# A change to a kernel

A Trainium2 kernel in Tile. Each change is traced through the code before it is run; then its result is given, and at the end why.

## The inputs

From the reference program:

~~~python
D_MODEL = 2048
BATCH = 1
SEQ = 256
DEPTH = 1
M_HEADS = 8
M_QK_DIM = 128
M_V_DIM = 256
M_CHUNK = 64
CONV_K = 4
M_QK = M_HEADS * M_QK_DIM
M_V = M_HEADS * M_V_DIM
D_HEADS = 8
D_QK_DIM = 128
D_V_DIM = 2 * D_QK_DIM
D_Q = D_HEADS * 2 * D_QK_DIM
D_V = D_HEADS * D_V_DIM
Q_BLOCK = 128
D_FF = -(-8 * D_MODEL // 768) * 256
EPS = 1e-6
IN_SIZES = (M_QK, M_QK, M_V, M_V, M_HEADS, M_HEADS, D_Q, D_Q, D_V, D_MODEL, D_MODEL)
N_IN = sum(IN_SIZES)
kernel_name = "hybrid_mlstm_diffattn_gated_block"
_drawn_inputs = setup_inputs
def setup_inputs(seed: int = 0) -> dict:
    key = jax.random.key(seed)
    ks = jax.random.split(key, 24)
    nrm = lambda k, shape, s: jax.random.normal(k, shape, jnp.float32) * s
    L = DEPTH
    f_bias = jnp.linspace(3.0, 6.0, M_HEADS, dtype=jnp.float32)[None, :] + nrm(ks[6], (L, M_HEADS), 0.1)
    return {
        "x": nrm(ks[0], (BATCH, SEQ, D_MODEL), 1.0),
        "attn_norm_w": 1.0 + nrm(ks[1], (L, D_MODEL), 0.02),
        "w_in": nrm(ks[2], (L, D_MODEL, N_IN), D_MODEL ** -0.5),
        "conv_w": nrm(ks[3], (L, CONV_K, 2 * M_QK), CONV_K ** -0.5),
        "conv_b": nrm(ks[4], (L, 2 * M_QK), 0.01),
        "b_igate": nrm(ks[5], (L, M_HEADS), 0.1),
        "b_fgate": f_bias,
        "mlstm_norm_w": 1.0 + nrm(ks[7], (L, M_V), 0.02),
        "lambda_q1": nrm(ks[8], (L, D_QK_DIM), 0.1),
        "lambda_k1": nrm(ks[9], (L, D_QK_DIM), 0.1),
        "lambda_q2": nrm(ks[10], (L, D_QK_DIM), 0.1),
        "lambda_k2": nrm(ks[11], (L, D_QK_DIM), 0.1),
        "diff_norm_w": 1.0 + nrm(ks[12], (L, D_V), 0.02),
        "w_branch_m": nrm(ks[13], (L, M_V, D_MODEL), M_V ** -0.5),
        "w_branch_d": nrm(ks[14], (L, D_V, D_MODEL), D_V ** -0.5),
        "w_out": nrm(ks[15], (L, D_MODEL, D_MODEL), D_MODEL ** -0.5),
        "ffn_norm_w": 1.0 + nrm(ks[16], (L, D_MODEL), 0.02),
        "w_ffn_gate": nrm(ks[17], (L, D_MODEL, D_FF), D_MODEL ** -0.5),
        "w_ffn_up": nrm(ks[18], (L, D_MODEL, D_FF), D_MODEL ** -0.5),
        "w_ffn_down": nrm(ks[19], (L, D_FF, D_MODEL), D_FF ** -0.5),
        "final_norm_w": 1.0 + nrm(ks[20], (D_MODEL,), 0.02),
    }
def setup_inputs(seed=0):
    import zlib
    import numpy as np
    out = dict(_drawn_inputs(seed))
    spreads = {}
    factors = {'attn_norm_w': 2.947,
     'conv_b': 62.071,
     'b_igate': 200.0,
     'mlstm_norm_w': 81.374,
     'lambda_k1': 2.859,
     'diff_norm_w': 64.996,
     'ffn_norm_w': 12.69,
     'final_norm_w': 23.781}
    for name, (base, spread) in spreads.items():
        noise = np.random.default_rng([zlib.crc32(name.encode()), seed]).standard_normal(out[name].shape)
        drawn = base * np.exp(spread * noise) if base else spread * noise
        out[name] = __import__('jax').numpy.asarray(drawn.astype(out[name].dtype))
    for name, factor in factors.items():
        out[name] = (out[name] * factor).astype(out[name].dtype)
    return out
~~~

## The kernel

This version passes the check below. Parts that the changes do not touch are left out, as marked.

~~~python
# ... lines 1 to 4 stand in the diff
from concourse._compat import with_exitstack
from concourse.masks import make_identity
F32 = mybir.dt.float32
F32R = mybir.dt.float32r
I32 = mybir.dt.int32
AF = mybir.ActivationFunctionType
ALU = mybir.AluOpType
AX = mybir.AxisListType
P = 128
S = 256
TT = S // P
D = 2048
NK = D // P
NH = 8
DK = 128
DV = 256
DFF = 5632
CONV_K = 4
EPS = 1e-6
LAM_INIT = 0.8 - 0.6 * math.exp(-0.3 * 0)
NEG = -1.0e30
OFF_MQ, OFF_MK, OFF_MV, OFF_MO = 0, 1024, 2048, 4096
# ... lines 27 to 36 stand in the diff
)
N_WARM = (6, 2)
TURN = {"q0", "k0", "hm1", "hm2", "hm3", "dq", "dk", "hd3", "y", "x1", "x1last", "g", "glast4"}
@with_exitstack
def hybrid_block(ctx, tc, x, attn_norm_w, w_in, conv_w, conv_b, b_igate, b_fgate, mlstm_norm_w,
                 lambda_q1, lambda_k1, lambda_q2, lambda_k2, diff_norm_w, w_branch_m, w_branch_d,
                 w_out, ffn_norm_w, w_ffn_gate, w_ffn_up, w_ffn_down, final_norm_w, out):
    nc = tc.nc
    PS = bass.MemoryType.PSUM
    traced0 = len(nc.cur_bb.bb.instructions)
    cp = ctx.enter_context(tc.tile_pool(name="cp", bufs=1))
    wp = ctx.enter_context(tc.tile_pool(name="wp", bufs=5))
    c4p = ctx.enter_context(tc.tile_pool(name="c4p", bufs=N_C4))
# ... lines 50 to 69 stand in the diff
            return t
# ... lines 71 to 76 stand in the diff
            for t in list(self.active):
                if t[0] > 0:
                    t[0] -= 1
                    continue
                try:
                    t[0] = next(t[1]) or 0
                except StopIteration:
                    t[2] = True
                    self.active.remove(t)
                    for q in self.lanes.values():
                        if q and q[0] is t:
                            q.pop(0)
        def until(self, cond, what=""):
            while not cond():
# ... lines 91 to 102 stand in the diff
    def three(o, a, b, first, last):
        nc.tensor.matmul(o, lhsT=a[0], rhs=b[0], start=first, stop=False)
        nc.tensor.matmul(o, lhsT=a[0], rhs=b[1], start=False, stop=False)
# ... lines 106 to 112 stand in the diff
        if scale_col is None:
            h = hi[:, 2 * pr:2 * pr + 2]
            nc.scalar.copy(out=h, in_=ps)
            nc.vector.tensor_tensor(out=lo[:, 2 * pr:2 * pr + 2], in0=ps, in1=h.bitcast(F32),
                                    op=ALU.subtract)
        else:
            for j in range(2):
                k = 2 * pr + j
                nc.scalar.activation(out=hi[:, k], in_=ps[:, j], func=AF.Identity, scale=scale_col(4 * g + k))
            for j in range(2):
                k = 2 * pr + j
                nc.vector.scalar_tensor_tensor(out=lo[:, k], in0=ps[:, j], scalar=scale_col(4 * g + k),
                                               in1=hi[:, k].bitcast(F32), op0=ALU.mult, op1=ALU.subtract)
    def across_task(kind, tile, dst, g, scale_col=None, rate=2):
        if kind in TURN:
            yield from turn_task(tile, dst, g, scale_col, rate)
        else:
            yield from transpose_task(lambda tt, j: tile[:, tt, j * P:(j + 1) * P], dst, g, scale_col)
    def transpose_task(src, dst, g, scale_col=None):
        yield 2
        dst.alloc(g)
        transpose_half(src, dst, g, 0, scale_col)
        yield 2
        transpose_half(src, dst, g, 1, scale_col)
        dst.ready[g] = True
# ... lines 138 to 144 left out
                yield
    def turn_task(src, dst, g, scale_col=None, rate=2):
        yield 1
        y = c4([P, 4, 4, TT, 32], "turned")
        for tt in range(TT):
            nc.vector.transpose(out=y[:, :, :, tt].rearrange("p b k s -> p k b s"),
                                in_=src[:, tt].rearrange("p (k b f) -> p k b f", k=4, f=32))
# ... lines 152 to 162 stand in the diff
            def i(k, n):
                return t[:, :, TT * k:TT * (k + n)].rearrange("p a u s -> p u a s")
            def o(x, k, n):
                return x[:, k:k + n].rearrange("p k (t a s) -> p (k t) a s", t=TT, s=32)
            if scale_col is None:
                nc.scalar.copy(out=o(hi, k, 2), in_=i(k, 2))
                nc.vector.tensor_tensor(out=o(lo, k, 2), in0=i(k, 2), in1=o(hi, k, 2).bitcast(F32), op=ALU.subtract)
            else:
                for j in (k, k + 1):
                    nc.scalar.activation(out=o(z, j, 1), in_=i(j, 1), func=AF.Identity, scale=scale_col(4 * g + j))
                nc.scalar.copy(out=hi[:, k:k + 2], in_=z[:, k:k + 2])
                nc.vector.tensor_tensor(out=lo[:, k:k + 2], in0=z[:, k:k + 2], in1=hi[:, k:k + 2].bitcast(F32),
# ... lines 175 to 180 stand in the diff
        def __init__(self, xt, w, c0, kts, name, done, first_kt=0):
            self.xt, self.done, self.name, self.k0, self.c0, self.kts = xt, done, name, first_kt, c0, kts
# ... lines 183 to 193 stand in the diff
                for j in range(0, len(g), 2):
                    self.units.append((p, len(self.groups) - 1, j))
            p.units = list(range(p.unit0, len(self.units)))
        def load(self, hook=None):
# ... lines 198 to 213 stand in the diff
                if p.by_token:
                    hi, lo = c4([P, 2, 512], "wht", F32R), c4([P, 2, 512], "wlt", F32R)
                else:
                    hi = wp.tile([P, 2, 512], F32R, tag="wh", name=f"wh_{p.name}")
                    lo = wp.tile([P, 2, 512], F32R, tag="wl", name=f"wl_{p.name}")
                self.parts[self.nsplit] = (hi, lo)
            hi, lo = self.parts[self.nsplit]
            r = self.raw[gi][:, j + i:j + i + step]
            nc.scalar.copy(out=hi[:, i:i + step], in_=r)
            nc.vector.tensor_tensor(out=lo[:, i:i + step], in0=r, in1=hi[:, i:i + step].bitcast(F32),
                                    op=ALU.subtract)
            self.part += step
            if self.part == 2:
                self.part = 0
                self.nsplit += 1
                if j == 2:
                    del self.raw[gi]
                    self.load()
        def split_to(self, u):
            while self.nsplit <= min(u, len(self.units) - 1):
# ... lines 234 to 240 stand in the diff
            for u in p.units:
                _, gi, j = feed.units[u]
                kts = feed.groups[gi][1][j:j + 2]
                if p.ahead:
                    feed.split_to(u + p.ahead)
                for i, kt in enumerate(kts):
                    if kt in p.hooks:
                        p.hooks[kt]()
                    hi, lo = feed.parts[u]
                    g = (kt - p.k0) // 4
                    side.until(lambda: p.xt.ready[g], p.name)
                    b = (hi[:, i], lo[:, i])
                    if p is first and kt == 0:
                        for n, (xi, wi) in enumerate(((0, 0), (1, 0), (0, 1))):
                            for tt in tts:
                                nc.tensor.matmul(acc[tt], lhsT=p.xt.get(0, tt)[xi], rhs=b[wi], start=n == 0, stop=False)
                    else:
                        for tt in tts:
                            three(acc[tt], p.xt.get(kt - p.k0, tt), b, kt == p.kts[0], kt == p.kts[-1])
                    side.tick()
            if p.by_token:
                p.done(acc, tts[0])
        if not p.by_token:
            p.done(acc)
    def rsqrt(v, n, name):
# ... lines 266 to 271 left out
        nc.vector.tensor_scalar(out=y.bitcast(I32), in0=iv, scalar1=-1.0, scalar2=1597463007.0,
                                op0=ALU.mult, op1=ALU.add)
        for i in range(3):
# ... lines 275 to 281 left out
            nc.vector.scalar_tensor_tensor(out=y2, in0=t, scalar=1.5, in1=y, op0=ALU.add, op1=ALU.mult)
            y = y2
        return y
    def mean_sq(ss, n, parts, name):
        v = small([P, n], f"ms_{name}")
        nc.vector.tensor_reduce(out=v, in_=ss, axis=AX.X, op=ALU.add)
        v2 = small([P, n], f"ms2_{name}")
        nc.vector.tensor_scalar(out=v2, in0=v, scalar1=1.0 / parts, scalar2=EPS,
                                op0=ALU.mult, op1=ALU.add)
        return v2
    def square_sum(src, acc):
        junk = t2([P, 512], "junk")
        nc.scalar.activation(out=junk[:, 0:src.shape[-1]], in_=src, func=AF.Square, accum_out=acc)
    allk = list(range(NK))
    XT = Split(4, "xt")
# ... lines 297 to 300 left out
    def load_x(c, i, n):
        m = 512 // n
        t = c4([P, TT, m], f"x{c}")
        nc.sync.dma_start(out=t, in_=x_v[c][:, :, i * m:(i + 1) * m])
        xs.setdefault(c, []).append(t)
# ... lines 306 to 309 left out
    nwa = c4([80, P], "nwa")
    nwb = c4([64, P], "nwb")
    rows = lambda v: v.rearrange("(r c) -> r c", c=P)
    nc.scalar.dma_start(out=nwa[0:16, :], in_=rows(attn_norm_w[0]))
    wz = c4([P, P], "wz")
# ... lines 315 to 317 left out
    warm = small([P, 1], "warm", bufs=1)
    nc.scalar.activation(out=warm, in_=ident[:, 0:1], func=AF.Square)
    mask_st = cp.tile([P, S], F32, name="mask_st")
# ... lines 321 to 329 left out
    attn_col = lambda kt: nw[:, kt:kt + 1]
    ffn_col = lambda kt: nw[:, 16 + kt:17 + kt]
    mn_col = lambda kt: nw[:, 32 + kt:33 + kt]
    dn_col = lambda kt: nw[:, 48 + kt:49 + kt]
    cb_col = lambda ft: nw[:, 64 + ft:65 + ft]
    cw_col = lambda j, ft: cw[:, j * 16 + ft:j * 16 + ft + 1]
    ssx = small([P, TT, 8], "ssx", bufs=1)
    nc.vector.memset(ssx, 0.0)
    def warm_up(n):
        wps = accp.tile([P, 512], F32, tag="acc", name="ps_warm")
        for _ in range(n):
            nc.tensor.matmul(wps[:, 0:P], lhsT=wz, rhs=wz, start=True, stop=True)
    def xt_half(c, pr, step):
        if pr == 0:
            XT.alloc(c)
        for k in (2 * pr, 2 * pr + 1):
            ps = trp.tile([P, 512], F32, tag="tr", name="ps_x") if k % 2 == 0 else at()
            for tt in range(TT):
                nc.tensor.transpose(ps[:, tt * P:(tt + 1) * P], x_cols(c, k)[:, tt], ident)
            hi, sc = XT.hi[c][:, k], attn_col(4 * c + k)
# ... lines 350 to 354 left out
        XT.ready[c] = True
    def x_squares(c):
        for tt in range(TT):
# ... lines 358 to 360 left out
        def f():
            c, j = kt // 4, kt % 4
            if kt < 2:
                xt_half(0, kt, 1)
                if kt == 0:
                    warm_up(N_WARM[1])
            if c < 3 and j >= 2:
                xt_half(c + 1, j - 2, 2)
            if j == 1 and c > 0:
                x_squares(c - 1)
            if kt == 14:
                feed.split_to(first.unit0 + 8)
                x_squares(3)
                rs1.append(rsqrt(mean_sq(ssx, TT, D, "x"), TT, "x"))
                feed.split_to(first.unit0 + 9)
        return f
    params = []
    def param_task():
# ... lines 379 to 383 left out
        ps = trp.tile([P, 512], F32, tag="tr", name="ps_nw")
# ... lines 385 to 391 left out
        for tt in range(TT):
# ... lines 393 to 395 left out
        for tt in range(TT):
# ... lines 397 to 401 left out
        for tt in range(TT):
# ... lines 403 to 405 left out
    def gates_load():
        raw = c4([P, NK, 16], "wg_raw")
# ... lines 408 to 412 left out
    def gates_task():
        raw, bg = wg_raw
# ... lines 415 to 431 left out
        ps = at()
        for tt in range(TT):
# ... lines 434 to 437 left out
        ps = at()
        for kt in allk:
# ... lines 440 to 482 left out
    def conv_task(tok, ft0, dst):
# ... lines 484 to 487 left out
        if dst.name in TURN:
            t = c4([P, 4, S], "turned")
            yield from turn(tok, t)
        for pr in range(2):
            y = t2([P, 2, S], "cv")
            if dst.name in TURN:
                ps = t[:, 2 * pr:2 * pr + 2]
            else:
                ps = trp.tile([P, 2, S], F32, tag="tr", name="ps_cv")
# ... lines 497 to 519 left out
        dst.ready[0] = True
# ... lines 521 to 544 left out
        nc.scalar.copy(out=ph, in_=pt)
# ... lines 546 to 548 left out
        for tt in range(TT):
# ... lines 550 to 554 left out
        for tt, o in enumerate(os):
            nc.vector.tensor_scalar(out=dn[:, tt, 0:1], in0=o[:, DV:DV + 1], scalar1=-1.0, scalar2=None, op0=ALU.mult)
        for tt, o in enumerate(os):
# ... lines 558 to 560 left out
        for tt, o in enumerate(os):
# ... lines 562 to 564 left out
        for tt in range(TT):
# ... lines 566 to 582 left out
        while not (all(t[2] for t in ts) and g in so):
# ... lines 584 to 587 left out
        for tt in range(TT):
# ... lines 589 to 598 left out
    def conv_done(side_name, half):
        def f(acc):
            tok = tokens_of(acc, "cv")
            dst = Split(1, f"{side_name}{half}")
            qk[side_name] = dst
            side.push("conv", conv_task(tok, (0 if side_name == "q" else 8) + 4 * half, dst))
        return f
    def mv_done(g):
        def f(acc):
            hi = vap.tile([P, TT, 2, DV + 2], F32R, tag="va", name="vah")
            lo = vap.tile([P, TT, 2, DV + 2], F32R, tag="va", name="val")
            values_of(acc, hi, lo)
            for tt in range(TT):
                nc.gpsimd.tensor_copy(out=hi[:, tt, :, DV:DV + 2], in_=one0[:, 0])
                nc.gpsimd.tensor_copy(out=lo[:, tt, :, DV:DV + 2], in_=one0[:, 1])
            side.push("groups", mlstm_group(g, qk["q"], qk["k"], (hi, lo)))
        return f
    def mo_done(g):
        def f(acc):
            t = c4([P, TT, 512], "so")
            sigmoid_of(acc, t)
            so[g] = t
# ... lines 621 to 623 left out
        def f(acc):
            t = c4([P, TT, 512], name)
            sigmoid_of(acc, t)
            dst.append(t)
        return f
    def bm_done(c):
        def f(acc):
            for tt in range(TT):
                nc.vector.tensor_tensor(out=ys[c][:, tt], in0=acc[tt], in1=ys[c][:, tt], op=ALU.mult)
        return f
    nlam = cp.tile([P, 1], F32, name="nlam")
    def lambda_task():
        lamt = c4([P, 4, DK], "lamt")
        for i, l in enumerate((lambda_q1, lambda_k1, lambda_q2, lambda_k2)):
            nc.sync.dma_start(out=lamt[:, i], in_=l[0].partition_broadcast(P))
        yield 8
        lsum = small([P, 2], "lsum", bufs=1)
        for i in range(2):
            nc.vector.tensor_tensor(out=lamt[:, 2 * i], in0=lamt[:, 2 * i], in1=lamt[:, 2 * i + 1], op=ALU.mult)
            nc.vector.tensor_reduce(out=lsum[:, i:i + 1], in_=lamt[:, 2 * i], axis=AX.X, op=ALU.add)
        yield 1
        lexp = small([P, 2], "lexp", bufs=1)
        nc.scalar.activation(out=lexp, in_=lsum, func=AF.Exp)
        yield 1
        nc.vector.scalar_tensor_tensor(out=nlam, in0=lexp[:, 1:2], scalar=-LAM_INIT, in1=lexp[:, 0:1],
                                       op0=ALU.add, op1=ALU.subtract)
    SCL = DK ** -0.5
    hdT = Split(4, "hdT")
    def diff_head(j, q, k, dv, hd, ssq):
        prs, zss = [], []
        for tt in range(TT):
            n = P * (tt + 1)
            sc = atp.tile([P, 2, S], F32, tag="at", name="ps_at")
            pr = t2([P, 2, S], "pr")
            mx = small([P, 2], "mx")
            for c in range(2):
                three(sc[:, c, 0:n], parts_of(q, 2 * j + c, slice(tt * P, (tt + 1) * P)),
                      parts_of(k, 2 * j + c, slice(0, n)), True, True)
            if tt:
                nc.scalar.copy(out=pr[:, :, 0:P], in_=sc[:, :, 0:P])
            for c in range(2):
                nc.vector.tensor_tensor(out=pr[:, c, n - P:n], in0=sc[:, c, n - P:n], in1=mask_ts, op=ALU.add)
# ... lines 666 to 669 left out
            for c in range(2):
                nc.scalar.activation(out=pr[:, c, 0:n], in_=pr[:, c, 0:n], func=AF.Exp, scale=SCL,
                                     bias=mx[:, c:c + 1], accum_out=zs[:, c:c + 1])
            prs.append(pr)
            zss.append(zs)
        yield 1
        for tt in range(TT):
# ... lines 677 to 683 left out
            nc.vector.scalar_tensor_tensor(out=pr[:, 0, 0:n], in0=pr[:, 0, 0:n], scalar=rz[:, 0:1],
                                           in1=pr[:, 1, 0:n], op0=ALU.mult, op1=ALU.add)
            yield
        yield 4
        psa = trp.tile([P, 512], F32, tag="tr", name="ps_aT")
        for tt in range(TT):
# ... lines 690 to 692 left out
        ah = t2([P, 384], "ah", F32R)
        al = t2([P, 384], "al", F32R)
        nc.scalar.copy(out=ah, in_=psa[:, 0:384])
        nc.vector.tensor_tensor(out=al, in0=psa[:, 0:384], in1=ah.bitcast(F32), op=ALU.subtract)
        del prs
        yield 4
        for tt in range(TT):
            o = at()
            for sb in range(tt + 1):
                c = (tt + sb) * P
                three(o[:, 0:DV], (ah[:, c:c + P], al[:, c:c + P]), (dv[0][:, sb, j], dv[1][:, sb, j]),
                      sb == 0, sb == tt)
            nc.scalar.copy(out=hd[:, tt, j], in_=o[:, 0:DV])
            yield 1
            square_sum(hd[:, tt, j], ssq[:, 2 * tt + j:2 * tt + j + 1])
    def diff_group(g, q, k, dv):
        while not (q.ready[0] and k.ready[0]):
            yield
        hd = c4([P, TT, 2, DV], "hd")
        ssq = small([P, 4], "ssq")
        ts = []
        for j in range(2):
            ts.append(side.spawn(diff_head(j, q, k, dv, hd, ssq)))
            yield 2
        while not all(t[2] for t in ts):
# ... lines 718 to 721 left out
        for tt in range(TT):
# ... lines 723 to 726 left out
        side.push("across", across_task(f"hd{g}", hd.rearrange("p t h d -> p t (h d)"), hdT, g, dn_col))
    def feat_done(side_name):
        def f(acc):
            tok = tokens_of(acc, "dqk")
            dst = Split(1, f"d{side_name}")
            qk[side_name] = dst
            side.push("conv", across_task("d" + side_name, tok, dst, 0, rate=2))
        return f
    def dv_done(g):
        def f(acc):
            hi, lo = c4([P, TT, 2, DV], "dvh", F32R), c4([P, TT, 2, DV], "dvl", F32R)
            values_of(acc, hi, lo)
# ... lines 739 to 745 stand in the diff
    r2 = lambda tt: rs2[0][:, tt:tt + 1]
    def bd_done(c):
        def f(acc):
            s = sgd[c]
            for tt in range(TT):
                nc.vector.tensor_tensor(out=s[:, tt], in0=acc[tt], in1=s[:, tt], op=ALU.mult)
                nc.vector.tensor_tensor(out=s[:, tt], in0=ys[c][:, tt], in1=s[:, tt], op=ALU.add)
            ys[c] = None
            t = c4([P, TT, 512], f"x1_{c}")
            nc.sync.dma_start(out=t, in_=x_v[c])
            x1.append(t)
            side.push("tr", across_task("y" if c < 3 else "ylast", s, yT, c, None, 2 if c < 3 else 4))
        return f
    def wo_done(c):
        def f(acc):
            t = x1[c]
            for tt in range(TT):
                nc.vector.tensor_tensor(out=t[:, tt], in0=acc[tt], in1=t[:, tt], op=ALU.add)
            side.push("tr", across_task("x1" if c < 3 else "x1last", t, x1T, c, ffn_col, 2 if c < 3 else 4))
            side.push("sq", wo_squares(c))
        return f
    def wo_squares(c):
        yield 4
        for tt in range(TT):
            square_sum(x1[c][:, tt], ss1[:, tt, c:c + 1])
            yield
        if c == 3:
# ... lines 773 to 794 stand in the diff
        for i in range(2):
            t = c4([P, 2, 512], f"fw{i}")
            nc.sync.dma_start(out=t.rearrange("p a b -> p (a b)"),
                              in_=final_norm_w[1024 * i:1024 * (i + 1)].partition_broadcast(P))
            fw.append(t)
    def fd_done(c, last):
        def f(acc):
            for tt in range(TT):
                nc.vector.tensor_tensor(out=x1[c][:, tt], in0=acc[tt], in1=x1[c][:, tt], op=ALU.add)
# ... lines 804 to 809 stand in the diff
        yield 1
        for tt in range(TT):
            square_sum(x1[c][:, tt], ss2[:, tt, c:c + 1])
            yield
            weigh(c, tt)
            yield
        if c == 2:
            for tt in range(TT):
                s = small([P, 1], f"s3_{tt}", bufs=1)
                nc.vector.tensor_reduce(out=s, in_=ss2[:, tt, 0:3], axis=AX.X, op=ALU.add)
                nc.vector.tensor_scalar(out=s, in0=s, scalar1=1.0 / D, scalar2=EPS, op0=ALU.mult, op1=ALU.add)
                s3.append(s)
    s3 = []
    def final_done(acc, tt):
        t = x1[3][:, tt]
        side.until(lambda: len(s3) == TT)
        nc.vector.tensor_tensor(out=t, in0=acc[tt], in1=t, op=ALU.add)
        sq = small([P, 1], f"sq_{tt}", bufs=1)
        square_sum(t, sq)
        sd, v, hv, r0, h, r = (small([P, 1], f"f{i}") for i in range(6))
        nc.scalar.activation(out=sd, in_=sq, func=AF.Sqrt, scale=1.0 / D, bias=s3[tt])
        nc.vector.tensor_scalar(out=v, in0=sq, scalar1=1.0 / D, scalar2=s3[tt], op0=ALU.mult, op1=ALU.add)
# ... lines 832 to 834 left out
        nc.vector.scalar_tensor_tensor(out=r, in0=h, scalar=1.5, in1=r0, op0=ALU.add, op1=ALU.mult)
        for c in range(4):
            o = x1[c][:, tt]
            if c == 3:
                nc.vector.scalar_tensor_tensor(out=o, in0=o, scalar=r, in1=fw[1][:, 1], op0=ALU.mult, op1=ALU.mult)
            elif c == 2:
                nc.scalar.activation(out=o, in_=o, func=AF.Identity, scale=r)
# ... lines 842 to 845 left out
    prods = []
    def add(xt, wt, c0, kts, name, done, first_kt=0):
        p = Product(xt, wt, c0, kts, name, done, first_kt)
        prods.append(p)
        return p
    def add_named(name):
        kind, i = name[:2], int(name[2:])
        if kind in ("mq", "mk"):
            return add(XT, w, (OFF_MQ if kind == "mq" else OFF_MK) + 512 * i, allk, name, conv_done(kind[1], i))
        if kind == "bm":
            return add(hmT, w_branch_m[0], 512 * i, allk, name, bm_done(i))
        if kind == "bd":
            return add(hdT, w_branch_d[0], 512 * i, allk, name, bd_done(i))
# ... lines 859 to 862 left out
        }[kind]
        return add(XT, w, off + 512 * i, allk, name, done)
    for name in ORDER.split():
        add_named(name)
    first = prods[0]
    first.ahead, first.steps = 0, {0: 1, 4: 2, 8: 2}
    first.hooks = {kt: start_hook(kt) for kt in allk}
# ... lines 870 to 883 stand in the diff
    warm_up(N_WARM[0])
    for c in range(2):
        load_x(c, 0, 2)
        feed.load(lambda j: load_x(c, 1, 2) if j == 2 else None)
    load_x(2, 0, 1)
    feed.load()
    load_x(3, 0, 1)
    ps = trp.tile([P, 512], F32, tag="tr", name="ps_nwa")
    nc.tensor.transpose(ps[:, 0:16], nwa[0:16, :], ident[0:16, 0:16])
    nc.vector.tensor_copy(out=nw[:, 0:16], in_=ps[:, 0:16])
    one0 = cp.tile([P, 2, 2, 2], F32, name="one0")
    nc.gpsimd.memset(one0[:, 0], 1.0)
    nc.gpsimd.memset(one0[:, 1], 0.0)
    for p in prods:
        if p is first:
            side.push("param", param_task())
        if p.name == "mk0":
            gates_load()
# ... lines 902 to 908 stand in the diff
    for i in nc.cur_bb.bb.instructions[traced0:]:
        before = last_on.get(i.engine)
        if before is not None:
            tc.add_manual_dep(i, before.name,
                              mybir.DependencyInfo(mybir.DependencyClass.NoSync, mybir.DependencyReason.DATA),
                              reason="program order")
        last_on[i.engine] = i
_INS = ['x', 'attn_norm_w', 'w_in', 'conv_w', 'conv_b', 'b_igate', 'b_fgate', 'mlstm_norm_w',
        'lambda_q1', 'lambda_k1', 'lambda_q2', 'lambda_k2', 'diff_norm_w', 'w_branch_m', 'w_branch_d',
        'w_out', 'ffn_norm_w', 'w_ffn_gate', 'w_ffn_up', 'w_ffn_down', 'final_norm_w']
_OUTS = [((1, 256, 2048), 'float32')]
def kernel(**inputs):
    import numpy as _np
    import concourse.bacc as _bacc
    import concourse.tile as _tile
    from concourse import mybir as _mybir
    from concourse.bass_utils import run_bass_kernel_spmd as _run
    nc = _bacc.Bacc("TRN2", target_bir_lowering=False, num_devices=1)
    arrays, args = {}, []
    for name in _INS:
        a = _np.ascontiguousarray(inputs[name])
        arrays[f"in_{name}_dram"] = a
        args.append(nc.dram_tensor(f"in_{name}_dram", a.shape, _mybir.dt.from_np(a.dtype), kind="ExternalInput").ap())
    for i, (shape, dtype) in enumerate(_OUTS):
        dt = _mybir.dt.from_np(_np.dtype(dtype))
        args.append(nc.dram_tensor(f"out_{i}_dram", shape, dt, kind="ExternalOutput").ap())
# ... lines 935 to 937 left out
    got = tuple(r.results[0][f"out_{i}_dram"] for i in range(len(_OUTS)))
    return got[0]
~~~

## The check

Each version is built for the chip and then run in the instruction-level simulator with its race detector on. The run must end, and the outputs must be finite and agree with the reference within bounds. A version can fail by a data race, a semaphore race, a deadlock, NaN or inf, wrong values, a read of memory that it has not written, or a refusal by the build. The simulator fills memory that was never written with NaN and refuses most reads of bytes that still belong to an earlier tile. Tile gives a tile its slot at its first write; tiles of one tag take their slots in the order in which the code first writes them, while other ready work may be reordered; a deadlock over slots is found when the kernel is built.

## Change 1, to the kernel above

~~~diff
--- before.py
+++ after.py
@@ -1,4 +1,5 @@
 import math
+from contextlib import ExitStack
 import concourse.bass as bass
 import concourse.tile as tile
 from concourse import mybir
@@ -27,10 +28,11 @@
 OFF_MI = 6144
 OFF_DQ, OFF_DK, OFF_DV = 6160, 8208, 10256
 OFF_GM, OFF_GD = 12304, 14352
-N_C4 = 25
+N_C4 = 23
 N_T2 = 9
+N_RAW = 4
 AHEAD = 4
-TURN_WAIT = 6
+TURN_OUT, TURN_BACK = 4, 4
 ORDER = (
     "mq0 mk0 mo0 mo1 mv0 mv1 mq1 mk1 mo2 mo3 mv2 mv3 gm0 gm1 gm2 gm3 bm0 bm1 bm2 bm3 "
     "dq0 dk0 dv0 dq1 dk1 dv1 dq2 dk2 dv2 dq3 dk3 dv3 gd0 gd1 gd2 gd3 bd0 bd1 bd2 bd3"
@@ -50,20 +52,32 @@
     vap = ctx.enter_context(tc.tile_pool(name="vap", bufs=4))
     smp = ctx.enter_context(tc.tile_pool(name="smp", bufs=4))
     drp = ctx.enter_context(tc.tile_pool(name="drp", bufs=3, space=bass.MemoryType.DRAM))
-    accp = ctx.enter_context(tc.tile_pool(name="accp", bufs=4, space=PS))
-    trp = ctx.enter_context(tc.tile_pool(name="trp", bufs=2, space=PS))
-    atp = ctx.enter_context(tc.tile_pool(name="atp", bufs=2, space=PS))
+    banks = ExitStack()
+    ctx.enter_context(banks)
+    accp = banks.enter_context(tc.tile_pool(name="accp", bufs=4, space=PS))
+    trp = banks.enter_context(tc.tile_pool(name="trp", bufs=2, space=PS))
+    atp = banks.enter_context(tc.tile_pool(name="atp", bufs=2, space=PS))
+    late = []
     def c4(shape, name, dt=F32):
         return c4p.tile(shape, dt, tag="c4", name=name)
+    def c4v(shape, name, dt=F32):
+        return vap.tile(shape, dt, tag="va", name=name)
     def small(shape, name, dt=F32, bufs=4):
         return smp.tile(shape, dt, tag=name, name=name, bufs=bufs)
     def t2(shape, name, dt=F32):
         return smp.tile(shape, dt, tag="t2", name=name, bufs=N_T2)
     def at():
         return atp.tile([P, 512], F32, tag="at", name="ps_at")
+    def bank(name):
+        if late:
+            return late[0].tile([P, 512], F32, tag="bank", name=name)
+        return accp.tile([P, 512], F32, tag="acc", name=name)
+    def feed_forward_banks():
+        banks.close()
+        late.append(ctx.enter_context(tc.tile_pool(name="bankp", bufs=8, space=PS)))
     class Side:
         def __init__(self):
-            self.active, self.lanes = [], {}
+            self.active, self.lanes, self.n = [], {}, 0
         def spawn(self, gen):
             t = [0, gen, False]
             self.active.append(t)
@@ -71,6 +85,7 @@
         def push(self, lane, gen):
             self.lanes.setdefault(lane, []).append(gen)
         def tick(self):
+            self.n += 1
             for q in self.lanes.values():
                 if q and (not isinstance(q[0], list)):
                     q[0] = self.spawn(q[0])
@@ -91,12 +106,31 @@
                 self.tick()
     side = Side()
     class Split:
-        def __init__(self, n4, name):
+        def __init__(self, n4, name, sums=()):
             self.hi, self.lo, self.ready, self.name = [None] * n4, [None] * n4, [False] * n4, name
+            self.sums, self.shi, self.slo, self.get_tile = sums, {}, {}, c4
         def alloc(self, g):
-            self.hi[g] = c4([P, 4, S], f"{self.name}h{g}", F32R)
-            self.lo[g] = c4([P, 4, S], f"{self.name}l{g}", F32R)
+            self.hi[g] = self.get_tile([P, 4, S], f"{self.name}h{g}", F32R)
+            self.lo[g] = self.get_tile([P, 4, S], f"{self.name}l{g}", F32R)
             return self.hi[g], self.lo[g]
+        def add_up(self, g, block):
+            z = c4([P, 4, 2, P], "sums")
+            out = [z[:, i] if len(block(0, 0).shape) == 3 else z[:, i].rearrange("p j (a s) -> p j a s", s=32)
+                   for i in range(4)]
+            a11, a12, a21, a22 = (block(t, h) for t in range(2) for h in range(2))
+            for o, x, y, op in ((out[0], a12, a22, ALU.add), (out[1], a21, a22, ALU.subtract),
+                                (out[2], out[0], a21, ALU.subtract), (out[3], a11, out[2], ALU.subtract)):
+                nc.vector.tensor_tensor(out=o, in0=x, in1=y, op=op)
+            self.shi[g] = c4([P, 4, 2, P], f"{self.name}sh{g}", F32R)
+            self.slo[g] = c4([P, 4, 2, P], f"{self.name}sl{g}", F32R)
+            nc.scalar.copy(out=self.shi[g], in_=z)
+            nc.vector.tensor_tensor(out=self.slo[g], in0=z, in1=self.shi[g].bitcast(F32), op=ALU.subtract)
+        def quarter(self, g, what, j):
+            if what in ("a", "b", "c", "d"):
+                i = "abcd".index(what)
+                return self.shi[g][:, i, j], self.slo[g][:, i, j]
+            t, h = what
+            return self.get(4 * g + 2 * h + j, t)
         def get(self, kt, tt):
             sl = slice(tt * P, (tt + 1) * P)
             return self.hi[kt // 4][:, kt % 4, sl], self.lo[kt // 4][:, kt % 4, sl]
@@ -106,7 +140,10 @@
         nc.tensor.matmul(o, lhsT=a[1], rhs=b[0], start=False, stop=last)
     def transpose_half(src, dst, g, pr, scale_col=None):
         hi, lo = dst.hi[g], dst.lo[g]
-        ps = trp.tile([P, 2, S], F32, tag="tr", name="ps_tr")
+        if late:
+            ps = late[0].tile([P, 2, S], F32, tag="bank", name="ps_tr")
+        else:
+            ps = trp.tile([P, 2, S], F32, tag="tr", name="ps_tr")
         for j in range(2):
             for tt in range(TT):
                 nc.tensor.transpose(ps[:, j, tt * P:(tt + 1) * P], src(tt, 2 * pr + j), ident)
@@ -152,11 +189,13 @@
             yield
         d = drp.tile([4, 32, 4, 256], F32, tag="d", name="across")
         nc.gpsimd.dma_start(out=d.rearrange("a f b n -> (a f) (b n)"), in_=y.rearrange("p b k t s -> p (b k t s)"))
+        del y
+        yield TURN_OUT
         t = c4([P, 4, 4 * TT, 32], "across")
         for b in range(4):
             nc.gpsimd.dma_start(out=t[32 * b:32 * b + 32].rearrange("p a u s -> p a (u s)"),
                                 in_=d[:, :, b].rearrange("a f n -> f a n"))
-        yield TURN_WAIT
+        yield TURN_BACK
         hi, lo = dst.alloc(g)
         z = None if scale_col is None else c4([P, 4, S], "scaled")
         for k in range(0, 4, 2):
@@ -175,6 +214,12 @@
                                         op=ALU.subtract)
             if k == 0:
                 yield
+        if g in dst.sums:
+            yield
+            if z is None:
+                dst.add_up(g, lambda tt, h: t[:, :, 4 * h:4 * h + 4].rearrange("p a (j t) s -> p t j a s", t=TT)[:, tt])
+            else:
+                dst.add_up(g, lambda tt, h: z[:, 2 * h:2 * h + 2, tt * P:(tt + 1) * P])
         yield
         dst.ready[g] = True
     class Product:
@@ -183,11 +228,115 @@
             self.w = w.rearrange("(kt p) n -> p kt n", p=P)
             self.groups = [kts[i:i + 4] for i in range(0, len(kts), 4)]
             self.hooks, self.ahead, self.by_token, self.steps = {}, AHEAD, False, {}
+    SEVEN = (("P3", (0, 1), None, (0, 1)), ("P1", (0, 0), None, (0, 0)), ("P2", (1, 0), None, "d"),
+             ("P4", (1, 0), (1, 1), "a"), ("P5", (1, 1), (0, 1), "b"), ("P6", (0, 1), (1, 0), "c"),
+             ("P7", (0, 0), (0, 1), (1, 0)))
+    class Op:
+        def __init__(self, pair, chunk, raw, half, add, uses, frees):
+            self.pair, self.chunk, self.raw, self.half, self.add = pair, chunk, raw, half, add
+            self.uses, self.frees, self.added, self.parts = uses, frees, False, None
+        def sum_up(self):
+            if self.add and not self.added:
+                o, x = (feed.raw[g][:, 2 * h:2 * h + 2] for g, h in ((self.raw, self.half), self.add))
+                nc.vector.tensor_tensor(out=o, in0=o, in1=x, op=ALU.add)
+            self.added = True
+        def split(self):
+            self.sum_up()
+            r = feed.raw[self.raw][:, 2 * self.half:2 * self.half + 2]
+            hi = wp.tile([P, 2, 512], F32R, tag="wh", name=f"wh_{self.pair.name}")
+            lo = wp.tile([P, 2, 512], F32R, tag="wl", name=f"wl_{self.pair.name}")
+            nc.scalar.copy(out=hi, in_=r)
+            nxt = feed.units[feed.nsplit + 1:feed.nsplit + 2]
+            if nxt and isinstance(nxt[0], Op):
+                nxt[0].sum_up()
+            nc.vector.tensor_tensor(out=lo, in0=r, in1=hi.bitcast(F32), op=ALU.subtract)
+            self.parts = hi, lo
+            for g in self.frees:
+                del feed.raw[g]
+                feed.load()
+    class Pair:
+        def __init__(self, xt, wa, ca, wb, cb, chunks, sums, name, post, first_chunk=0):
+            self.xt, self.chunks, self.sums, self.name, self.post, self.g0 = xt, chunks, sums, name, post, first_chunk
+            self.cols = [(w.rearrange("(kt p) n -> p kt n", p=P), c) for w, c in ((wa, ca), (wb, cb))]
+            self.banks, self.finished, self.ahead = {}, {}, AHEAD
+        def plan(self, feed):
+            keys, sevens, plain = {}, [], []
+            for ch in self.chunks:
+                if ch in self.sums:
+                    for i, (bank_, (blk, h), add, x) in enumerate(SEVEN):
+                        frees = [(ch, 1)] if i == 5 else [(ch, 0)] if i == 6 else []
+                        sevens.append((ch, (ch, blk), h, add and ((ch, add[0]), add[1]), [(bank_, x)], frees))
+                else:
+                    for blk in range(2):
+                        for h in range(2):
+                            uses = [((("P1", "P7"), ("P2", "P8"))[blk][t], (t, h)) for t in range(TT)]
+                            plain.append((ch, (ch, blk), h, None, uses, [(ch, blk)] if h else []))
+            order = []
+            while sevens or plain:
+                order += [sevens.pop(0)] if sevens else []
+                order += [plain.pop(0)] if plain else []
+            self.ops = []
+            for ch, raw, h, add, uses, frees in order:
+                if raw not in keys:
+                    keys[raw] = len(feed.groups)
+                    feed.groups.append((self, raw))
+                self.ops.append(Op(self, ch, keys[raw], h, add and (keys[add[0]], add[1]), uses,
+                                   [keys[f] for f in frees]))
+            feed.units += self.ops
+            names = [b for op in self.ops for b, _ in op.uses]
+            self.left = {b: 2 * names.count(b) for b in names}
+        def source(self, raw):
+            ch, blk = raw
+            w_, c = self.cols[blk]
+            return w_[:, 4 * ch:4 * ch + 4, c:c + 512]
+        def run(self):
+            side.push("post", self.post(self))
+            u0 = feed.units.index(self.ops[0])
+            for n, op in enumerate(self.ops):
+                feed.split_to(u0 + n + self.ahead)
+                g = op.chunk - self.g0
+                side.until(lambda: self.xt.ready[g], self.name)
+                hi, lo = op.parts
+                for j in range(2):
+                    for b, x in op.uses:
+                        first = b not in self.banks
+                        if first:
+                            self.banks[b] = bank(f"acc_{self.name}_{b}")
+                        self.left[b] -= 1
+                        three(self.banks[b], self.xt.quarter(g, x, j), (hi[:, j], lo[:, j]), first, self.left[b] == 0)
+                        if self.left[b] == 0:
+                            self.finished[b] = side.n
+                    if len(op.uses) == 2 or j == 1:
+                        side.tick()
+        def after(self, b, ticks):
+            while b not in self.finished or side.n < self.finished[b] + ticks:
+                yield
+    def quarters(pair):
+        def op(o, i0, i1, op_):
+            nc.vector.tensor_tensor(out=o, in0=i0, in1=i1, op=op_)
+        ps = pair.banks
+        yield from pair.after("P3", 2)
+        s3, u, v, x = (t2([P, 512], f"q{i}") for i in range(4))
+        nc.scalar.copy(out=s3, in_=ps["P3"])
+        yield from pair.after("P6", 2)
+        op(u, s3, ps["P6"], ALU.subtract)
+        op(v, u, ps["P4"], ALU.add)
+        yield
+        op(x, v, ps["P5"], ALU.subtract)
+        op(u, ps["P5"], u, ALU.subtract)
+        for t, c, b, o, op_ in ((0, 0, "P1", s3, ALU.add), (1, 0, "P7", v, ALU.subtract),
+                                (0, 1, "P2", u, ALU.add), (1, 1, "P8", x, ALU.add)):
+            yield from pair.after(b, 2)
+            op(o, ps[b], o, op_)
+            yield t, c, o
     class Feed:
         def __init__(self):
             self.groups, self.units, self.nload, self.nsplit = [], [], 0, 0
             self.raw, self.parts, self.part = {}, {}, 0
         def add(self, p):
+            if isinstance(p, Pair):
+                p.plan(self)
+                return
             p.unit0 = len(self.units)
             for g in p.groups:
                 self.groups.append((p, g))
@@ -198,16 +347,23 @@
             if self.nload == len(self.groups):
                 return
             p, g = self.groups[self.nload]
-            raw = wp.tile([P, 4, 512], F32, tag="wr", name=f"wr_{p.name}", bufs=3)
-            step = p.steps.get(g[0], 4)
-            for j in range(0, 4, step):
-                if hook is not None:
-                    hook(j)
-                nc.sync.dma_start(out=raw[:, j:j + step],
-                                  in_=p.w[:, g[0] + j:g[0] + j + step, p.c0:p.c0 + 512])
+            raw = wp.tile([P, 4, 512], F32, tag="wr", name=f"wr_{p.name}", bufs=N_RAW)
+            if isinstance(p, Pair):
+                nc.sync.dma_start(out=raw, in_=p.source(g))
+            else:
+                step = p.steps.get(g[0], 4)
+                for j in range(0, 4, step):
+                    if hook is not None:
+                        hook(j)
+                    nc.sync.dma_start(out=raw[:, j:j + step],
+                                      in_=p.w[:, g[0] + j:g[0] + j + step, p.c0:p.c0 + 512])
             self.raw[self.nload] = raw
             self.nload += 1
         def split(self, step=2):
+            if isinstance(self.units[self.nsplit], Op):
+                self.units[self.nsplit].split()
+                self.nsplit += 1
+                return
             p, gi, j = self.units[self.nsplit]
             i = self.part
             if i == 0:
@@ -234,7 +390,10 @@
                 self.split()
     feed = Feed()
     def run(p):
-        acc = [accp.tile([P, 512], F32, tag="acc", name=f"acc_{p.name}_{tt}") for tt in range(TT)]
+        if isinstance(p, Pair):
+            p.run()
+            return
+        acc = [bank(f"acc_{p.name}_{tt}") for tt in range(TT)]
         if p.by_token:
             p.start()
         for tts in ([(0,), (1,)] if p.by_token else [(0, 1)]):
@@ -739,7 +898,7 @@
             side.push("groups", diff_group(g, qk["q"], qk["k"], (hi, lo)))
         return f
     yT = Split(4, "yT")
-    x1T = Split(4, "x1T")
+    x1T = Split(4, "x1T", {0})
     x1 = []
     rs2 = []
     ss1 = small([P, TT, 4], "ss1", bufs=1)
@@ -773,22 +932,21 @@
             yield 1
             rs2.append(rsqrt(mean_sq(ss1, TT, D, "x1"), TT, "x1"))
     parts = [(0, 4), (4, 8), (8, 11)]
-    gs = {}
-    def fg_done(f_):
-        def f(acc):
+    def gate_up_post(gT, i):
+        def task(pair):
             g = c4([P, TT, 512], "g")
-            for tt in range(TT):
-                nc.scalar.activation(out=g[:, tt], in_=acc[tt], func=AF.Silu, scale=r2(tt))
-            gs[f_] = g
-        return f
-    def fu_done(f_, gT, i):
-        def f(acc):
-            g = gs.pop(f_)
-            for tt in range(TT):
-                nc.vector.scalar_tensor_tensor(out=g[:, tt], in0=acc[tt], scalar=r2(tt), in1=g[:, tt],
-                                               op0=ALU.mult, op1=ALU.mult)
-            side.push("tr", across_task("g" if i < len(gT.hi) - 1 else f"glast{len(gT.hi)}", g, gT, i, None, 2 if i < len(gT.hi) - 1 else 4))
-        return f
+            for got in quarters(pair):
+                if got is None:
+                    yield
+                    continue
+                t, c, q = got
+                if c == 0:
+                    nc.scalar.activation(out=g[:, t], in_=q, func=AF.Silu, scale=r2(t))
+                else:
+                    nc.vector.scalar_tensor_tensor(out=g[:, t], in0=q, scalar=r2(t), in1=g[:, t],
+                                                   op0=ALU.mult, op1=ALU.mult)
+            side.push("tr", across_task("g", g, gT, i))
+        return task
     ss2 = small([P, TT, 4], "ss2", bufs=1)
     fw = []
     def load_fw():
@@ -804,6 +962,18 @@
             if last:
                 side.push("fin", final_squares(c))
         return f
+    def down_post(c, last):
+        def task(pair):
+            for got in quarters(pair):
+                if got is None:
+                    yield
+                    continue
+                t, j, q = got
+                nc.vector.tensor_tensor(out=x1[c + j][:, t], in0=x1[c + j][:, t], in1=q, op=ALU.add)
+            if last:
+                for j in range(2):
+                    side.push("fin", final_squares(c + j))
+        return task
     def weigh(c, tt):
         nc.vector.tensor_tensor(out=x1[c][:, tt], in0=x1[c][:, tt], in1=fw[c // 2][:, c % 2], op=ALU.mult)
     def final_squares(c):
@@ -870,14 +1040,17 @@
     for c in range(4):
         add(yT, w_out[0], 512 * c, allk, f"wo{c}", wo_done(c))
     for pi, (f0, f1) in enumerate(parts):
-        gT = Split(f1 - f0, f"gT{pi}")
-        lastp = pi == len(parts) - 1
+        gT = Split(f1 - f0, f"gT{pi}", {0})
+        gT.get_tile = lambda shape, name, dt: (c4v if int(name[-1]) >= 2 else c4)(shape, name, dt)
+        last = pi == len(parts) - 1
         for f_ in range(f0, f1):
-            add(x1T, w_ffn_gate[0], 512 * f_, allk, f"fg{f_}", fg_done(f_))
-            add(x1T, w_ffn_up[0], 512 * f_, allk, f"fu{f_}", fu_done(f_, gT, f_ - f0))
-        for c in range(4):
-            p = add(gT, w_ffn_down[0], 512 * c, list(range(4 * f0, 4 * f1)), f"fd{pi}{c}",
-                    fd_done(c, lastp), 4 * f0)
+            prods.append(Pair(x1T, w_ffn_gate[0], 512 * f_, w_ffn_up[0], 512 * f_, list(range(4)), {0}, f"fgu{f_}",
+                              gate_up_post(gT, f_ - f0)))
+        for c in (0,) if last else (0, 2):
+            prods.append(Pair(gT, w_ffn_down[0], 512 * c, w_ffn_down[0], 512 * (c + 1), list(range(f0, f1)), {f0},
+                              f"fd{pi}{c}", down_post(c, last), f0))
+        for c in (2, 3) if last else ():
+            p = add(gT, w_ffn_down[0], 512 * c, list(range(4 * f0, 4 * f1)), f"fd{pi}{c}", fd_done(c, last), 4 * f0)
     p.by_token, p.done, p.start = True, final_done, lambda: None
     for p in prods:
         feed.add(p)
@@ -902,7 +1075,9 @@
             side.push("conv", gates_task())
         if p.name == "bm0":
             side.push("param", lambda_task())
-        if p.name == "fg0":
+        if p.name == "fgu0":
+            feed_forward_banks()
+        if p.name == "fd20":
             load_fw()
         run(p)
     last_on = {}
~~~

### Trace

1. The diff, hunk by hunk:
- `ExitStack` is imported.
- `N_C4` goes 25 to 23, `N_RAW = 4` is new, and `TURN_WAIT` becomes `TURN_OUT, TURN_BACK = 4, 4`.
- The PSUM pools go under `banks`; `c4v` (tag "va"), `bank` and `feed_forward_banks` (8 banks) are new.
- `side.n` counts ticks.
- `Split` gains `sums`, `add_up` and `quarter`.
- `transpose_half` may use tag "bank".
- `turn_task` waits between its DMA out and its DMA back, and may form sums.
- `SEVEN`, `Op`, `Pair` and `quarters` are new; `Feed` accepts pairs, with tag "wr" at 4 slots.
- `run` dispatches pairs. x1T and gT get sums for group 0.
- Gate/up and most down products become pairs. `load_fw` moves to "fd20".

2. Is the seven-product algebra right? `add_up` gives a=a12+a22, b=a21-a22, c=a12+a22-a21, d=a11-a12-a22+a21. The raw adds give P4=a(B12+B22), P5=b(B21+B22), P6=c(B21+B12+B22), P7=a21(B11+B12+B21+B22), with P3=a12·B21, P1=a11·B11 and P2=d·B12. `quarters` forms P1+P3; P7-(P3-P6+P4)=a21·B11+a22·B21; P2+P5-P3+P6=a11·B12+a12·B22; and P8+(P3-P6+P4-P5)=a21·B12+a22·B22 for the sevens chunk. All four are correct. Plain chunks add to P1, P7, P2 and P8, the same destinations.

3. Can `nxt[0].sum_up()` change the raw before `lo` reads it? P2 reads half (1,0) and P4 adds into it. The order alternates sevens and plain ops, and there are 12 plain ops (8 in the last part's down pair), so a plain op follows every seven. P4's add is traced in that plain op, after P2's `lo`. P5's add reads (0,1) before P6 changes it. This closes.

4. Raw groups: the three starting loads keep three outstanding. Keys are K0=(0,0), K1=(1,0), K2=(0,1), K3=(1,1), K4=(2,0). Op 3 frees K1 and loads K3; op 5 uses K3; op 7 frees it and loads K4; op 9 uses K4; op 10 frees K2; op 12 frees K0. Eight groups, eight frees. No key is read before its load.

5. Operands of `add_up`: the gT view is [128,2,4,32] with steps 64, 256, 1, three free dims like the existing `i(k, n)`. The u index is (k t), so `4 * h:4 * h + 4` holds k=2h and 2h+1. The x1T view reads `z` after both halves are written. Each new Vector operation in `quarters` has at most one PSUM input, as the Trainium skill's PSUM page requires.

6. Banks: first writes come as P3, P1, P7, P2, P8, P4, P5, P6. The next pair takes four slots left by P3 to P6. The last outputs are read about two ticks into it, before its op 5 needs P8. Each bank has one start, so no group clears another's bits. The "ylast" transpose ends before wo0 can end, so no old-pool tile is asked for later.

7. c4 in the feed-forward: x1 4, x1T 8, its sums 2, gT groups 0 and 1 4, its sums 2, total 20, with g, turned or across beside them. That fits 23. The token-wise tail has 12 weight tiles, gT 4, x1 4, fw 2, total 22. `load_fw` at fd20 precedes the first `weigh`. The "va" slots hold gT groups 2 and 3, four tiles.

8. The smaller pool also governs the earlier phases. Does attention fit 23? XT holds 8 tiles until gd3 has read them. The branch gates in `ys` hold 4 until bd (`t = c4([P, TT, 512], name)`; the line that binds them is left out, but `bm_done` and `bd_done` use them). That is 12.

9. The last attention group, with tick 0 at the end of dv2 and 16 ticks per product. q3's across task is pushed at 16 and k3's at 32 on the same "conv" lane. A `yield 4` costs five ticks, so a turn takes about 14 ticks to its `alloc` and 16 in all. k3 starts near 35, writes its `across` tile near 44 and allocates hi/lo near 49. dv3 ends at 48 and first-writes `dvh` and `dvl` there.

10. Live then: XT 8, ys 4, hdT groups 0 and 1 4, q3 2, dv3 2, k3's `across` 1, making 21. Group 2 of hdT started near tick 5, when k2 became ready. Its head work and across task (some yields are left out) bring its own `alloc` near 48. With it live the count is 23; if not, its hd tile usually takes a slot, making 22. k3's two tiles then bring 25, or 24.

11. Could something already traced free one? `dst.alloc` of k3 needs hi and lo while `t` is still read by the subtraction. XT waits for the gd matmuls, later on TensorE. ys and hdT wait for bd uses still ahead. q3 and dv3 wait for group 3, which spins until `k.ready[0]`, after this very split. The explicit program-order edges forbid reordering these past the blocked copy. Even without `t`, XT 8 + ys 4 + hdT 6 + q3/k3 4 + dv 2 = 24 before group 3's scores.

12. Does that count disagree with the passing code? With 25 slots, 24 lasting tiles plus one `across` tile fit exactly. Now there are 23. `c4v` could have relieved this, but `dv_done` still calls `c4`. The split of the turn wait does not lower this sum.

13. A narrow escape: group 2 might have no c4 tile live when k3 allocates. The left-out yields leave that open, so the cycle is likely but not proved.

14. Forecast: the arithmetic, raw ordering, banks and feed-forward slots close. The ranking fault is the c4 pool at the fourth attention group, where about 24 or 25 tiles are wanted from 23 slots and every holder waits on later work. The expected first failure is a slot deadlock at the build.

Verdict before the run: it deadlocks (chance of passing: 42 in 100).

### Result

The version deadlocked.

~~~text
DeadlockException: Deadlock detected!
Tile dvh_6361 (needed by I-6363, InstActivation from kernel.py::557) is waiting for a slot of tag 'c4' of pool 'c4p' (bufs=23); all of that tag's slots are held by across_6303, dkh0_6357, dkl0_6358, dqh0_6170, dql0_6171, hdTh0_4978, hdTh1_5621, hdTh2_6264, hdTl0_4979, hdTl1_5622, hdTl2_6265, xth0_148, xth1_199, xth2_263, xth3_332, xtl0_149, xtl1_200, xtl2_264, xtl3_333, y0_2824, y1_3049, y2_3244, y3_3406.
Tile wr_gd1_6470 (needed by I-6471, InstDMACopy from kernel.py::358) is waiting for a slot of tag 'wr' of pool 'wp' (bufs=4); all of that tag's slots are held by wr_gd0_6250, wr_gd0_6295, wr_gd1_6343, wr_gd1_6393.
If the tiles on a line above must be live at the same time, raise bufs= for their tag or give some of them another tag.
  line 1110, in kernel: with _tile.TileContext(nc) as tc:
~~~

## Trying a fix

Steps 8 to 12 found it: `dvh_6361` finds 23 slots full, 8 XT, 4 `y`, 6 hdT, 4 q/k and `across_6303`; with `dvl`, 25 are needed. `N_C4 = 23` paid for `N_RAW = 4`, though only three raw tiles are ever outstanding; trading back supplies both.

~~~diff
--- before.py
+++ after.py
@@ -29,7 +29,7 @@
 OFF_DQ, OFF_DK, OFF_DV = 6160, 8208, 10256
 OFF_GM, OFF_GD = 12304, 14352
-N_C4 = 23
+N_C4 = 25
 N_T2 = 9
-N_RAW = 4
+N_RAW = 3
 AHEAD = 4
 TURN_OUT, TURN_BACK = 4, 4
~~~

The two dv tiles bring the count to exactly 25. At hdT group 3 it is about 24, with XT, `ys`, two or three gates, `across` and `scaled`. Two 4 KiB slots replace one 8 KiB raw slot, so the space is that of the passing version. Each raw load follows the traced last use of a freed raw tile, so three slots cannot close a cycle. The untested seven-product phase remains the main risk. Chance of passing: 79 in 100.

The patched version passed the check.

The run confirms that the "c4" cycle is gone and that nothing hidden behind it fails the check; the patched version was not run on a chip. The patch cures the fault. It gives up the smaller "c4" pool and the fourth "wr" slot, with any earlier raw load that slot allowed; neither edit was tested alone. "only three raw tiles are ever outstanding" is true of `feed.raw`, but the message shows four slots held. The gates counted in the forecast rest on left-out lines.

## Why change 1 failed

A tile takes its slot at its first write, and it then needs a slot of its tag that is free, or whose earlier tile has its last use at a point that does not wait for that write. The check's text gives the first half, and the message shows a tile waiting for a held slot. The last loop ties each instruction to the one before it on its engine, so later readers on that engine cannot pass the blocked write, and the last readers on other engines wait for work traced behind it. The old value of `N_C4`, which the patch restores, is just enough for the 25 tiles counted here, with no slot to spare.

On a chip. The build stops while the instructions are being ordered, so no program exists and nothing reaches a chip.

The trace in hindsight. The trace's forecast of a slot deadlock was right, and steps 8 and 12 decided it, with the sum that ends step 11. Step 9 is false where it puts k3's hi/lo "near 49", after dv3's end at 48: `dkh0` and `dkl0` held slots while `dvh` waited. Step 10 is false where it counts "dv3 2" as live before them, and where "k3's two tiles then bring 25". If the numbers in the names follow the order of the code, its "near 48" for the `alloc` of group 2 is late as well, since `hdTh2_6264` comes before `across_6303`. Step 11 is false where it makes "`dst.alloc` of k3" the blocked request. The total of 25 stands, and the patched version passed with 25 slots. Steps 10 and 13 rested on left-out yields; the result settles that group 2 of hdT was live.

To carry over. When a change shrinks a shared tag's `bufs`, recount the tiles live in the earlier phases that use the tag, including ones the change does not touch, such as both value tiles at the last attention group.
